# A change to a kernel

A Trainium2 kernel in Tile for eight cores. Each change is traced through the code before it is run; then its result is given, and at the end why.

## The inputs

From the reference program:

~~~python
D_MODEL = 1024
BATCH = 1
SEQ = 256
DEPTH = 2
HEAD_DIM = 64
ROPE_THETA = 10000.0
EPS = 1e-6
NEG = -1e30
TINY = 1e-30
FORCE_SCORE = 1e9
DIL_PAIRS = ((128, 1), (512, 4), (2048, 16))
N_DIL = 3
A_HEADS_PER_GROUP = 8
A_HEADS = N_DIL * A_HEADS_PER_GROUP
A_BLOCK = 128
A_OUT = A_HEADS_PER_GROUP * HEAD_DIM
B_Q_HEADS = 8
B_KV_HEADS = 2
B_GQA = B_Q_HEADS // B_KV_HEADS
CMP_LEN = 32
CMP_STRIDE = 16
CMP_HIDDEN = 256
SEL_LEN = 64
N_SELECT = 16
WIN = 512
B_BLOCK = 128
B_OUT = B_Q_HEADS * HEAD_DIM
D_FF = 2816
CONV_W = 3
A_QKV = 3 * A_HEADS * HEAD_DIM
B_QD = B_Q_HEADS * HEAD_DIM
B_KV = 3 * 2 * B_KV_HEADS * HEAD_DIM
B_GATE = 3 * B_Q_HEADS
MERGE = 2 * D_MODEL
N_IN = A_QKV + B_QD + B_KV + B_GATE + MERGE
IN_SPLITS = (A_QKV, A_QKV + B_QD, A_QKV + B_QD + B_KV, A_QKV + B_QD + B_KV + B_GATE)
kernel_name = 'hybrid_dilated_nsa_convffn'
_drawn_inputs = setup_float32
def setup_float32(seed: int = 0) -> dict:
    key = jax.random.key(0)
    ks = jax.random.split(key, 18)
    def nrm(k, shape, fan):
        return jax.random.normal(k, shape, jnp.float32) * fan ** -0.5
    def gain(k, shape):
        return 1.0 + 0.01 * jax.random.normal(k, shape, jnp.float32)
    return {
        'x': jax.random.normal(ks[0], (BATCH, SEQ, D_MODEL), jnp.float32),
        'norm_mix_g': gain(ks[1], (DEPTH, D_MODEL)),
        'w_in': nrm(ks[2], (DEPTH, D_MODEL, N_IN), D_MODEL),
        'a_q_g': gain(ks[3], (DEPTH, HEAD_DIM)),
        'a_k_g': gain(ks[4], (DEPTH, HEAD_DIM)),
        'b_q_g': gain(ks[5], (DEPTH, HEAD_DIM)),
        'b_k_g': gain(ks[6], (DEPTH, 3, HEAD_DIM)),
        'cmp_pos': 0.02 * jax.random.normal(ks[7], (DEPTH, 2, CMP_LEN, HEAD_DIM), jnp.float32),
        'cmp_w1': nrm(ks[8], (DEPTH, 2, CMP_LEN * HEAD_DIM, CMP_HIDDEN), CMP_LEN * HEAD_DIM),
        'cmp_w2': nrm(ks[9], (DEPTH, 2, CMP_HIDDEN, HEAD_DIM), CMP_HIDDEN),
        'w_proj_a': nrm(ks[10], (DEPTH, A_OUT, D_MODEL), A_OUT),
        'w_proj_b': nrm(ks[11], (DEPTH, B_OUT, D_MODEL), B_OUT),
        'w_out': nrm(ks[12], (DEPTH, D_MODEL, D_MODEL), D_MODEL),
        'norm_ffn_g': gain(ks[13], (DEPTH, D_MODEL)),
        'w_up': nrm(ks[14], (DEPTH, D_MODEL, 2 * D_FF), D_MODEL),
        'conv_w': nrm(ks[15], (DEPTH, CONV_W, D_FF), CONV_W),
        'conv_b': 0.01 * jax.random.normal(ks[16], (DEPTH, D_FF), jnp.float32),
        'w_down': nrm(ks[17], (DEPTH, D_FF, D_MODEL), D_FF),
    }
def setup_float32(seed=0):
    import zlib
    import numpy as np
    out = dict(_drawn_inputs(seed))
    spreads = {}
    factors = {'norm_mix_g': 8.0,
     'a_q_g': 8.0,
     'a_k_g': 8.0,
     'b_q_g': 8.0,
     'b_k_g': 8.0,
     'cmp_pos': 8.0,
     'norm_ffn_g': 5.255,
     'conv_b': 7.788}
    for name, (base, spread) in spreads.items():
        noise = np.random.default_rng([zlib.crc32(name.encode()), seed]).standard_normal(out[name].shape)
        drawn = base * np.exp(spread * noise) if base else spread * noise
        out[name] = __import__('jax').numpy.asarray(drawn.astype(out[name].dtype))
    for name, factor in factors.items():
        out[name] = (out[name] * factor).astype(out[name].dtype)
    return out
def setup_inputs():
    return {k: jnp.asarray(v).astype(jnp.bfloat16) for k, v in setup_float32(0).items()}
~~~

## The kernel

This version passes the check below. Parts that the changes do not touch are left out, as marked.

~~~python
import numpy as np
import concourse.bass as bass
from concourse import mybir
BF = mybir.dt.bfloat16
HF = mybir.dt.float16
F32 = mybir.dt.float32
I32 = mybir.dt.int32
ALU = mybir.AluOpType
ACTF = mybir.ActivationFunctionType
AX = mybir.AxisListType
ALL8 = ("core_a", "core_b", "hbm")
GROUPS = [list(range(8))]
NEG = -1e30
EPS = 1e-6
# ... lines 15 to 24 left out
def _host_tables():
# ... lines 26 to 39 left out
    add = [np.where(m, 0.0, NEG).astype(np.float32) for m in ms]
    qm = np.zeros((128, 4, 384), np.float32)
    km = np.zeros((128, 4, 384), np.float32)
# ... lines 43 to 54 left out
    valid = (q >= 31).astype(np.float32).reshape(2, 128).T
    return rope, ropec, qm, km, cq, ck, valid
def kernel(tc, ins, outs):
# ... lines 58 to 61 left out
    V, A, P, T, SP = nc.vector, nc.scalar, nc.gpsimd, nc.tensor, nc.sync
# ... lines 63 to 90 left out
    ):
        def ps(shape, dt=F32):
            return psp.tile(shape, dt, tag="ps", name="ps")
        def W(shape, dt, name, bufs=1):
            return wk.tile(shape, dt, tag=name, name=name, bufs=bufs)
        def C(shape, dt, name):
            return cst.tile(shape, dt, name=name)
        idb = C([128, 128], BF, "idb")
        idf = C([128, 128], F32, "idf")
        idh = C([128, 128], HF, "idh")
        R1 = C([32, 128], BF, "R1")
        R2 = C([24, 128], BF, "R2")
        xnat = wk.tile([128, 2, 1024], BF, tag="cr", name="xnat")
# ... lines 104 to 108 left out
        mhalf = C([128, 18], F32, "mhalf")
# ... lines 110 to 119 left out
        Wqk = C([128, 8, 9, 64], BF, "Wqk")
        Wv = C([128, 8, 320], BF, "Wv")
        Wc = C([128, 8, 2, 2, 64], BF, "Wc")
        W1 = C([128, 32, 64], BF, "W1")
        Wm = [C([128, 8, 2, 128], BF, f"Wm{l}") for l in range(2)]
        Wg = [C([128, 8, 24], BF, f"Wg{l}") for l in range(2)]
        W2 = [C([64, 8, 192], BF, f"W2{l}") for l in range(2)]
        Wp = [C([128, 8, 128], BF, f"Wp{l}") for l in range(2)]
        Wo = [C([128, 8, 128], BF, f"Wo{l}") for l in range(2)]
        Wu = [C([128, 8, 2, 352], BF, f"Wu{l}") for l in range(2)]
        Wd = [C([128, 3, 1024], BF, f"Wd{l}") for l in range(2)]
# ... lines 131 to 176 left out
        nT = C([128, 768], BF, "nT")
# ... lines 178 to 180 left out
        qZl = C([128, 4, 256], HF, "qZl")
        V.memset(qZ[:], 0.0)
        V.memset(qZl[:], 0.0)
        Wgt = C([128, 8, 3], BF, "Wgt")
# ... lines 185 to 187 left out
        PT = C([128, 5, 256], HF, "PT")
# ... lines 189 to 215 left out
        qm = C([128, 4, 384], BF, "qm")
        km = C([128, 4, 384], BF, "km")
        cq = C([128, 2, 16], BF, "cq")
        ck = C([128, 256], BF, "ck")
        valid = C([128, 2], F32, "valid")
        ohc = C([128, 128], BF, "ohc")
# ... lines 222 to 233 left out
        SP.dma_start(out=idf[:], in_=d_idf[:])
        gv = C([128, 16], F32, "gv")
        cvp = C([128, 24], F32, "cvp")
        cvh = C([128, 24], F32, "cvh")
        go = C([128, 4], F32, "go")
# ... lines 239 to 249 stand in the diff
        def warm(n):
            wp_ = ps([128, 256])
            for _ in range(n):
                T.matmul(wp_[:], lhsT=warm_src[:, 0:128], rhs=warm_src[:], start=True, stop=True)
# ... lines 254 to 263 left out
        def diag(rstd):
            dg = W([128, 2, 128], HF, "dg")
            for b in range(2):
                V.tensor_scalar(dg[:, b, :], idh[:], rstd[:, b:b + 1], None, ALU.mult)
            return dg
        def bcast_rows(rstd, dg=None):
            if dg is None:
# ... lines 271 to 277 stand in the diff
            ms = W([128, 2], F32, "ms", 2)
            rstd = W([128, 2], F32, "rstd", 2)
            V.tensor_scalar(ms[:], ss, 1.0 / 1024, EPS, ALU.mult, ALU.add)
            P.tensor_tensor(rstd[:], ms[:], mhalf[:, 0:2], ALU.pow)
            return ms, rstd
# ... lines 283 to 309 left out
        def fold_gates(l):
# ... lines 311 to 313 left out
            w3 = wgs[:].rearrange("p (k j) -> p k j", j=3)
            V.tensor_copy(Wgt[:, :, 0:2], w3[:, :, 1:3])
# ... lines 316 to 322 stand in the diff
            def send(dst, src, **kw):
                sem = sems.pop(0)
                inc = cc.remote_dma_broadcast_einops(dst[:], src[:], remote_sem=sem, **kw)
                return lambda: cc.wait_inc(sem, inc, acquire=[dst[:]])
            def xchg(dst, src, **kw):
                send(dst, src, **kw)()
# ... lines 329 to 357 left out
            x1g = None
            for l in range(2):
                hp = l == 0
                if hp:
                    pt = ps([128, 16], BF)
# ... lines 363 to 369 stand in the diff
                        xps.append(xp)
                        for k4 in range(4):
                            k = kk * 4 + k4
# ... lines 373 to 379 stand in the diff
                        V.tensor_scalar(hT[:, k, :], xT[:, k, :], gv[:, k:k + 1], None, ALU.mult)
                    for k in range(8):
                        V.scalar_tensor_tensor(hL[:, k, :], xT[:, k, :], gv[:, k:k + 1], hT[:, k, :], ALU.mult, ALU.subtract)
                    ssx = W([128, 2], F32, "ss")
                    jx = W([128, 1024], BF, "mt")
                    for b in range(2):
                        A.activation(jx[:], xnat[:, b, :], ACTF.Square, accum_out=ssx[:, b:b + 1])
# ... lines 387 to 397 stand in the diff
                if hp:
                    cr = W([128, 2, 9, 64], F32, "cr")
                    qh = W([128, 2, 9, 64], HF, "qh")
                    ql = W([128, 2, 9, 64], HF, "ql")
                else:
                    cr = W([128, 2, 9, 64], HF, "cr")
                    qh = W([128, 2, 9, 64], HF, "qh")
# ... lines 405 to 408 left out
                def proj(b, w):
                    h0, nh = 4 * w, 4 + w
                    raw[b, w] = ps([128, 256 + 64 * w])
                    n_ = 0
# ... lines 413 to 419 stand in the diff
                    r = raw[b, w][:].rearrange("p (h d) -> p h d", d=64)
                    s2 = W([128, 5, 64], F32 if hp else BF, "s2", 2)
                    A.activation(s2[:, 0:nh, :], r, ACTF.Square)
                    if not hp:
                        A.copy(r16[:, b, h0:h0 + nh, :], r)
                        r = r16[:, b, h0:h0 + nh, :]
                    V.reduce_sum(ssq[:, b, h0:h0 + nh], s2[:, 0:nh, :], axis=AX.X)
                    ta = W([128, 5, 64], F32 if hp else HF, "ta", 2)
                    tb = W([128, 5, 64], F32 if hp else HF, "tb", 2)
                    V.tensor_tensor(ta[:, 0:nh, :], r, tab[:, 0, b, h0:h0 + nh, :], ALU.mult)
                    for s in range(2):
                        V.tensor_tensor(tb[:, 0:nh, 32 * s:32 * s + 32], r[:, :, 32 * (1 - s):32 * (1 - s) + 32], tab[:, 1, b, h0:h0 + nh, 32 * s:32 * s + 32], ALU.mult)
                    (P if hp else V).tensor_tensor(cr[:, b, h0:h0 + nh, :], ta[:, 0:nh, :], tb[:, 0:nh, :], ALU.add)
                def cproj():
# ... lines 434 to 445 stand in the diff
                    return ph
                gg = W([128, 2, 4], F32, "gg")
                g0 = W([64, 30], F32, "g0")
                g1 = W([64, 30], F32, "g1")
                def gelu_a():
                    A.activation(g0[:], ph[:], ACTF.Square, bias=bi[:])
# ... lines 452 to 457 stand in the diff
                    V.scalar_tensor_tensor(hs[:, 0:30], g0[:], 1.0, g1[:], ALU.add, ALU.mult)
                    rx = send(evC[l], hs, repeat="R p f -> S p R f")
                    P.memset(Wp[0][:, 0, 0:1] if l == 0 else Wu[1][:, 0, 0, 0:1], 0.0)
                    if l == 0:
                        load_late0()
                        load_ffn(0)
                        load_q(1)
# ... lines 465 to 491 stand in the diff
                    bi = pos_bias(0)
# ... lines 493 to 499 stand in the diff
                    if b == 0:
                        V.tensor_tensor(dst[:, 0], cr[:, 0], rqb(0), ALU.mult)
                    else:
                        P.tensor_tensor(dst[:, 1, 4:9, :], cr[:, 1, 4:9, :], rq[:, 1, 4:9].unsqueeze(2).to_broadcast([128, 5, 64]), ALU.mult)
                        V.tensor_tensor(dst[:, 1, 0:4, :], cr[:, 1, 0:4, :], rq[:, 1, 0:4].unsqueeze(2).to_broadcast([128, 4, 64]), ALU.mult)
                for b in range(2):
                    rmul(cr if hp else qh, b)
# ... lines 507 to 529 stand in the diff
                            T.transpose(pq[:, j, bb * 128:(bb + 1) * 128], srcs[:, bb, c:c + 2, :].rearrange("p h d -> p (h d)"), idh[:])
                        for j, c in ((0, 4), (1, 6)):
# ... lines 532 to 537 stand in the diff
                A.copy(kT[:, 2, :], pl[:])
                if hp:
                    V.tensor_tensor(ql[:, 1], cr[:, 1], qh[:, 1], ALU.subtract)
                def smm(o, qi, j, qb, last):
                    T.matmul(o, lhsT=qZ[:, qi, qb * 128:qb * 128 + 128], rhs=kT[:, j, 0:128 * (qb + 1)], start=False, stop=last)
                smm(X0[:, 0, :], 0, 0, 0, False)
# ... lines 544 to 555 left out
                rc = W([64, 8, 15], HF, "rc")
                rct = W([64, 8, 15], HF, "rct")
# ... lines 558 to 563 stand in the diff
                T0 = ps([128, 2, 256])
                T.matmul(T0[:], lhsT=idb[:], rhs=km[:, 0:2, 0:256], start=True, stop=False)
                T.matmul(T0[:], lhsT=kT[:, 0, 0:128], rhs=qZ[:, 0:2, :], start=False, stop=False)
                V.tensor_reduce(out=mx[:, 0:1], in_=X0[:].rearrange("p a b -> p (a b)"), op=ALU.max, axis=AX.X)
                V.tensor_reduce(out=mx[:, 1:2], in_=X1[:].rearrange("p a b -> p (a b)"), op=ALU.max, axis=AX.X)
# ... lines 569 to 586 stand in the diff
                    for a_, q_ in tl:
                        T.matmul(T0[:], lhsT=a_[:, 0, 0:128], rhs=q_[:, 0:2, :], start=False, stop=False)
                def terms1(tl):
                    for a_, q_ in tl:
                        T.matmul(T1[:], lhsT=a_[:, 1, 0:128], rhs=q_[:, 2:4, :], start=False, stop=False)
# ... lines 592 to 595 left out
                def terms3(tl):
                    for a_, q_ in tl:
                        T.matmul(T3[:, 0:2, :], lhsT=a_[:, 0, 128:256], rhs=q_[:, 0:2, 128:256], start=False, stop=False)
                        T.matmul(T3[:, 2:4, :], lhsT=a_[:, 1, 128:256], rhs=q_[:, 2:4, 128:256], start=False, stop=False)
                if not hp:
                    T1 = ps([128, 2, 256])
                pn = ps([1, 256], BF)
                for b in range(2):
                    T.transpose(pn[:, b * 128:(b + 1) * 128], nm[:, b:b + 1], idb[:])
                if hp:
# ... lines 606 to 620 stand in the diff
                terms0(LO)
                T.matmul(T0[:], lhsT=ohc[:], rhs=nT[:, 0:256].unsqueeze(1).to_broadcast([128, 2, 256]), start=False, stop=True)
                A.activation(PT[:, 0:2, :], T0[:], ACTF.Exp, scale=0.125)
                A.copy(vcm[0:15, 0:64], pk[:, 64:128])
                T3 = ps([128, 4, 128])
                pnb = ps([1, 512], BF)
# ... lines 627 to 638 stand in the diff
                nk = 1
# ... lines 640 to 648 stand in the diff
                T.matmul(T3[:, 0:2, :], lhsT=ohc[:], rhs=nT[:, 128:256].unsqueeze(1).to_broadcast([128, 2, 128]), start=False, stop=False)
                T.matmul(T3[:, 2:4, :], lhsT=ohc[:], rhs=nT[:, 0:512].rearrange("p (a b) -> p a b", a=2)[:, :, 128:256], start=False, stop=True)
                A.activation(PT1[:, 0:4, :], T3[:], ACTF.Exp, scale=0.125)
                S4 = ps([128, 2, 15])
                T.matmul(S4[:], lhsT=idb[:], rhs=cq[:, :, 0:15], start=True, stop=False)
# ... lines 654 to 668 left out
                if hp:
                    T.matmul(stc[:], lhsT=kcT[:, 1, 0:15], rhs=qZ[:, 3, :], start=False, stop=False)
                    T.matmul(stc[:], lhsT=kcT[:, 0, 0:15], rhs=qZl[:, 3, :], start=False, stop=False)
                for b in range(2):
                    T.transpose(pnc[:, b * 128:(b + 1) * 128], nmc[:, b:b + 1], idb[:])
# ... lines 674 to 683 stand in the diff
                    for h in hs_:
                        items.append((PT[:, h, 128 * b:128 * b + 128], vv[:, 0, h, :]))
                        if b == 1:
                            items.append((PT1[:, h, :], vv[:, 1, h, :]))
# ... lines 688 to 696 stand in the diff
                    pvs(u, b, 0, (0, 1, 2))
# ... lines 698 to 724 stand in the diff
                if l == 0:
# ... lines 726 to 732 stand in the diff
                    V.tensor_copy(cvp[:], pcv[:])
                    pgo = ps([128, 32], BF)
                    T.transpose(pgo[:], gown_n[:], idb[0:32, 0:32])
                    V.tensor_copy(go[:], pgo[:, 0:4])
                    V.tensor_scalar(go5[:], go[:], 0.5, None, ALU.mult)
# ... lines 738 to 768 stand in the diff
                    load_c(1)
# ... lines 770 to 801 stand in the diff
                    zz = W([128, 256], F32, "zz", 2)
# ... lines 803 to 846 stand in the diff
                    rx_s()
                else:
# ... lines 849 to 862 stand in the diff
                        rx()
        for b, eng in ((0, SP), (1, A)):
            eng.dma_start(out=out[0, b * 128:(b + 1) * 128, :].rearrange("p (r d) -> p r d", d=128), in_=evZ[b][:])
~~~

## The check

Each version is built for the chip and then run in the instruction-level simulator with its race detector on. The run must end, and the outputs must be finite and agree with the reference within bounds. A version can fail by a data race, a semaphore race, a deadlock, NaN or inf, wrong values, a read of memory that it has not written, or a refusal by the build. The simulator fills memory that was never written with NaN and refuses most reads of bytes that still belong to an earlier tile. Tile gives a tile its slot at its first write; tiles of one tag take their slots in the order in which the code first writes them, while other ready work may be reordered; a deadlock over slots is found when the kernel is built.

## Change 1, to the kernel above

~~~diff
--- before.py
+++ after.py
@@ -239,11 +239,11 @@
         go5 = C([128, 4], F32, "go5")
         dgw = C([128, 2, 3, 3, 128], BF, "dgw")
         idh5 = C([128, 128], HF, "idh5")
-        evO = [C([128, 8, 256], HF, "evO")] * 2
-        evM = [C([128, 8, 256], HF, "evM")] * 2
-        evX = [C([128, 8, 256], HF, f"evX{l}") for l in range(2)]
-        evD = [C([128, 8, 256], HF, "evD")] * 2
-        evY = [C([128, 8, 256], HF, "evY0")]
+        evO = [[C([128, 8, 128], HF, f"evO{b}") for b in range(2)]] * 2
+        evM = [[C([128, 8, 128], HF, f"evM{b}") for b in range(2)]] * 2
+        evX = [[C([128, 8, 128], HF, f"evX{l}{b}") for b in range(2)] for l in range(2)]
+        evD = [[C([128, 8, 128], HF, f"evD{b}") for b in range(2)]] * 2
+        evY = [C([128, 8, 128], HF, f"evY{b}") for b in range(2)]
         evZ = [C([128, 8, 128], BF, f"evZ{b}") for b in range(2)]
         evC = [C([64, 8, 32], HF, f"evC{l}") for l in range(2)]
         evS = [C([128, 8, 2], F32, f"evS{l}") for l in range(3)]
@@ -271,7 +271,7 @@
                 dg = diag(rstd)
             pb = ps([128, 256])
             T.matmul(pb[:], lhsT=ones_h[:], rhs=dg[:].rearrange("p b c -> p (b c)"), start=True, stop=True)
-            rB = W([128, 256], F32, "rB", 2)
+            rB = W([128, 256], F32, "rB")
             A.copy(rB[:], pb[:])
             return rB
         def rstd_of(ss):
@@ -316,7 +316,7 @@
             V.tensor_copy(Wgt[:, :, 2:3], w3[:, :, 0:1])
         with tc.manual_schedule(), tc.collective(
             replica_groups=GROUPS,
-            shared_outs=[t[:] for t in evO[:1] + evM[:1] + evX + evD[:1] + evY + evZ + evC + evS],
+            shared_outs=[t[:] for t in evO[0] + evM[0] + evX[0] + evX[1] + evD[0] + evY + evZ + evC + evS],
             sems=26,
         ) as cc:
             sems = list(cc.sems)
@@ -363,7 +363,7 @@
                     T.transpose(pt[:], R1[0:16, :], idb[0:16, 0:16])
                     V.tensor_copy(gv[:], pt[:])
                     hT = W([128, 8, 256], HF, "hT")
-                    hL = W([128, 8, 256], HF, "dn")
+                    hL = W([128, 8, 256], HF, "tab1")
                     xps = []
                     for kk in range(2):
                         xp = ps([128, 4, 256], BF)
@@ -373,7 +373,7 @@
                             for b in range(2):
                                 T.transpose(xp[:, k4, b * 128:(b + 1) * 128], xnat[:, b, k * 128:(k + 1) * 128], idb[:])
                     warm(12)
-                    xT = W([128, 8, 256], BF, "tab1")
+                    xT = W([128, 8, 256], BF, "xT")
                     A.copy(xT[:, 0:4, :], xps[0][:])
                     V.tensor_copy(xT[:, 4:8, :], xps[1][:])
                     for k in range(8):
@@ -387,11 +387,19 @@
                     fold_gates(0)
                     ms, rstd = rstd_of(ssx[:])
                 else:
-                    hT, hL = evY[0], None
+                    hT, hL = None, None
                     ms, rstd = recv_stats(evS[1])
                 epm = W([128, 2], F32, "epm")
                 V.tensor_scalar(epm[:], ms[:], EPS, None, ALU.mult)
                 hr = W([128, 2], F32, "hr")
+                def tok(src, k, b):
+                    return src[:, k, b * 128:(b + 1) * 128] if hp else evY[b][:, k, :]
+                def mm_all(o, lhsT, k, last):
+                    if hp:
+                        T.matmul(o, lhsT=lhsT, rhs=hT[:, k, :], start=(k == 0), stop=last)
+                    else:
+                        for b in range(2):
+                            T.matmul(o[:, b * 128:(b + 1) * 128], lhsT=lhsT, rhs=evY[b][:, k, :], start=(k == 0 and b == 0), stop=(last and b == 1))
                 raw = {}
                 npass = 2 if hp else 1
                 ssq = W([128, 2, 9], F32, "ssq")
@@ -413,7 +421,7 @@
                     for ip in range(npass):
                         src = hT if ip == 0 else hL
                         for k in range(8):
-                            T.matmul(raw[b, w][:], lhsT=src[:, k, b * 128:(b + 1) * 128], rhs=Wqk[:, k, h0:h0 + nh, :].rearrange("p h d -> p (h d)"), start=(n_ == 0), stop=(n_ == 8 * npass - 1))
+                            T.matmul(raw[b, w][:], lhsT=tok(src, k, b), rhs=Wqk[:, k, h0:h0 + nh, :].rearrange("p h d -> p (h d)"), start=(n_ == 0), stop=(n_ == 8 * npass - 1))
                             n_ += 1
                 def post(b, w):
                     h0, nh = 4 * w, 4 + w
@@ -434,12 +442,11 @@
                     pc = ps([128, 2, 256])
                     for h in range(2):
                         for k in range(8):
-                            T.matmul(pc[:, h, :], lhsT=Wc[:, k, h].rearrange("p j d -> p (j d)"), rhs=hT[:, k, :], start=(k == 0), stop=(k == 7))
+                            mm_all(pc[:, h, :], Wc[:, k, h].rearrange("p j d -> p (j d)"), k, k == 7)
                     return pc
                 def scale_c():
                     V.tensor_tensor(tC[:], pc[:], rB[:].unsqueeze(1).to_broadcast([128, 2, 256]), ALU.mult)
-                def hidden():
-                    ph = ps([64, 30])
+                def hidden(ph):
                     tCv = tC[:].rearrange("p h (b s) -> p h b s", s=16)
                     for p_ in range(32):
                         T.matmul(ph[:], lhsT=W1[:, p_, :], rhs=tCv[:, :, p_ // 16:p_ // 16 + 15, p_ % 16], start=(p_ == 0), stop=(p_ == 31))
@@ -452,6 +459,8 @@
                     V.tensor_scalar(g1[:], ph[:], bi[:], None, ALU.add)
                     V.tensor_scalar(g0[:], g0[:], 0.044715, 1.0, ALU.mult, ALU.add)
                     V.tensor_tensor(g0[:], g0[:], g1[:], ALU.mult)
+                    if hp:
+                        A.copy(qh[:, 1], cr[:, 1])
                     A.activation(g0[:], g0[:], ACTF.Tanh, scale=0.7978845608028654)
                     V.tensor_scalar(g1[:], g1[:], 0.5, None, ALU.mult)
                 def gelu_b():
@@ -465,27 +474,31 @@
                     else:
                         load_ffn(1)
                     return rx
-                def vproj(b):
-                    t = ps([128, 323])
-                    for k in range(8):
-                        T.matmul(t[:, 0:320], lhsT=hT[:, k, b * 128:(b + 1) * 128], rhs=Wv[:, k, :], start=(k == 0), stop=(k == 7))
-                    for k in range(8):
-                        T.matmul(t[:, 320:323], lhsT=hT[:, k, b * 128:(b + 1) * 128], rhs=Wgt[:, k, :], start=(k == 0), stop=(k == 7))
+                pvs_ = {}
+                def vproj_mm(b, k0, k1):
+                    if b not in pvs_:
+                        pvs_[b] = ps([128, 323])
+                    t = pvs_[b]
+                    for k in range(k0, k1):
+                        T.matmul(t[:, 0:320], lhsT=tok(hT, k, b), rhs=Wv[:, k, :], start=(k == 0), stop=False)
+                        T.matmul(t[:, 320:323], lhsT=tok(hT, k, b), rhs=Wgt[:, k, :], start=False, stop=(k == 7))
+                def vproj_out(b):
+                    t = pvs_[b]
                     A.activation(vv[:, b, :, 0:64], t[:, 0:320].rearrange("p (h d) -> p h d", d=64), ACTF.Copy, scale=rstd[:, b:b + 1])
                     A.activation(gg[:, b, 1:4], t[:, 320:323], ACTF.Tanh, scale=hr[:, b:b + 1])
-                proj(0, 0)
-                if not hp:
-                    dg = diag(rstd)
-                post(0, 0)
-                proj(1, 0)
-                post(1, 0)
-                proj(0, 1)
-                post(0, 1)
-                if hp:
-                    dg = diag(rstd)
-                V.tensor_scalar(hr[:], rstd[:], 0.5, None, ALU.mult)
-                proj(1, 1)
-                post(1, 1)
+                V.memset(gg[:, :, 0:1], 1.0)
+                order = ((0, 0), (1, 0), (0, 1), (1, 1)) if hp else ((0, 0), (0, 1), (1, 0), (1, 1))
+                for i_, (b, w) in enumerate(order):
+                    proj(b, w)
+                    if i_ == (2 if hp else 0):
+                        if hp:
+                            post(b, w)
+                        dg = diag(rstd)
+                        V.tensor_scalar(hr[:], rstd[:], 0.5, None, ALU.mult)
+                        if not hp:
+                            post(b, w)
+                    else:
+                        post(b, w)
                 rB = bcast_rows(rstd, dg)
                 pc = cproj()
                 if hp:
@@ -493,7 +506,18 @@
                 for b in range(2):
                     V.tensor_scalar(ssq[:, b, :], ssq[:, b, :], 1.0 / 64, epm[:, b:b + 1], ALU.mult, ALU.add)
                 scale_c()
-                ph = hidden()
+                ph_ = ps([64, 30])
+                pq, pk_, pl = ps([128, 2, 256], HF), ps([128, 2, 256], HF), ps([128, 256], HF)
+                X0 = ps([128, 3, 128])
+                X1 = ps([128, 2, 256])
+                X2 = ps([128, 2, 256])
+                X3 = ps([128, 512])
+                T.matmul(X0[:], lhsT=idb[:], rhs=qm[:, 0:3, 0:128], start=True, stop=False)
+                T.matmul(X1[:], lhsT=idb[:], rhs=qm[:, 0:2, 128:384], start=True, stop=False)
+                T.matmul(X2[:], lhsT=idb[:], rhs=qm[:, 2:4, 128:384], start=True, stop=False)
+                ph = hidden(ph_)
+                T.matmul(X3[:, 0:384], lhsT=idb[:], rhs=qm[:, 3, :], start=True, stop=False)
+                T.matmul(X3[:, 384:512], lhsT=idb[:], rhs=qm[:, 3, 0:128], start=False, stop=False)
                 rq = newton(ssq, [128, 2, 9], "rq", F32 if hp else HF)
                 rqb = lambda b: rq[:, b, :].unsqueeze(2).to_broadcast([128, 9, 64])
                 def rmul(dst, b):
@@ -507,23 +531,14 @@
                 if hp:
                     A.copy(qh[:, 0], cr[:, 0])
                 gelu_a()
-                if hp:
-                    A.copy(qh[:, 1], cr[:, 1])
                 rx_c = gelu_b()
                 if hp:
                     tabc = build_tabc(0)
                     V.tensor_tensor(ql[:, 0], cr[:, 0], qh[:, 0], ALU.subtract)
-                pq, pk_, pl = ps([128, 2, 256], HF), ps([128, 2, 256], HF), ps([128, 256], HF)
-                X0 = ps([128, 3, 128])
-                X1 = ps([128, 2, 256])
-                X2 = ps([128, 2, 256])
-                X3 = ps([128, 512])
-                T.matmul(X0[:], lhsT=idb[:], rhs=qm[:, 0:3, 0:128], start=True, stop=False)
-                T.matmul(X1[:], lhsT=idb[:], rhs=qm[:, 0:2, 128:384], start=True, stop=False)
-                T.matmul(X2[:], lhsT=idb[:], rhs=qm[:, 2:4, 128:384], start=True, stop=False)
-                T.matmul(X3[:, 0:384], lhsT=idb[:], rhs=qm[:, 3, :], start=True, stop=False)
-                T.matmul(X3[:, 384:512], lhsT=idb[:], rhs=qm[:, 3, 0:128], start=False, stop=False)
-                vproj(0)
+                vproj_mm(0, 0, 8)
+                vproj_out(0)
+                V.tensor_scalar(gg[:, 0, :], gg[:, 0, :], 0.5, 0.5, ALU.mult, ALU.add)
+                V.tensor_tensor(gg[:, 0, 3:4], gg[:, 0, 3:4], valid[:, 0:1], ALU.mult)
                 def tp(srcs, pq, pk_, pl):
                     for bb in range(2):
                         for j, c in ((0, 0), (1, 2)):
@@ -532,6 +547,7 @@
                             T.transpose(pk_[:, j, bb * 128:(bb + 1) * 128], srcs[:, bb, c:c + 2, :].rearrange("p h d -> p (h d)"), idh[:])
                         T.transpose(pl[:, bb * 128:(bb + 1) * 128], srcs[:, bb, 7:9, :].rearrange("p h d -> p (h d)"), idh[:])
                 tp(qh, pq, pk_, pl)
+                vproj_mm(1, 0, 5)
                 A.copy(kT[:, 0:2, :], pk_[:])
                 V.tensor_copy(qZ[0:64, 0:4:2, :], pq[0:64])
                 V.tensor_copy(qZ[64:128, 1:4:2, :], pq[64:128])
@@ -558,6 +574,13 @@
                 P.tensor_scalar(rct[:], evC[l][:, :, 0:15], e2t[:, 0:1], None, ALU.mult)
                 P.tensor_scalar(rc[:], evC[l][:, :, 15:30], e2t[:, 1:2], None, ALU.mult)
                 P.tensor_tensor(rc[:], rc[:], rct[:], ALU.add)
+                vproj_mm(1, 5, 8)
+                if hp:
+                    kTl = W([128, 3, 256], HF, "kTl")
+                    pq2, pk2, pl2 = ps([128, 2, 256], HF), ps([128, 2, 256], HF), ps([128, 256], HF)
+                    tp(ql, pq2, pk2, pl2)
+                    A.copy(kTl[:, 0:2, :], pk2[:])
+                    A.copy(kTl[:, 2, :], pl2[:])
                 pk = ps([15, 192])
                 for r in range(8):
                     T.matmul(pk[:], lhsT=rc[:, r, :], rhs=W2[l][:, r, :], start=(r == 0), stop=(r == 7))
@@ -569,18 +592,19 @@
                 V.tensor_reduce(out=mx[:, 2:4], in_=X2[:], op=ALU.max, axis=AX.X)
                 V.tensor_scalar(nm[:, 0:1], mx[:, 0:1], -1.0, None, ALU.mult)
                 V.tensor_scalar(nm[:, 1:2], mx[:, 1:2], mx[:, 2:3], -1.0, ALU.max, ALU.mult)
-                if hp:
-                    kTl = W([128, 3, 256], HF, "kTl")
-                    pq2, pk2, pl2 = ps([128, 2, 256], HF), ps([128, 2, 256], HF), ps([128, 256], HF)
-                    tp(ql, pq2, pk2, pl2)
-                    A.copy(kTl[:, 0:2, :], pk2[:])
-                    A.copy(qZl[0:64, 0:4:2, :], pq2[0:64])
-                    A.copy(qZl[64:128, 1:4:2, :], pq2[64:128])
-                    A.copy(kTl[:, 2, :], pl2[:])
+                kss = W([15, 1], F32, "kss")
+                rk = W([15, 1], F32, "rk")
+                kj = W([15, 64], F32, "kj")
+                A.activation(kj[:], pk[:, 0:64], ACTF.Square, accum_out=kss[:])
+                V.tensor_scalar(kss[:], kss[:], 1.0 / 64, EPS, ALU.mult, ALU.add)
+                P.tensor_tensor(rk[:], kss[:], mhalf[0:15, 0:1], ALU.pow)
                 V.tensor_reduce(out=mx[:, 4:5], in_=X3[:, 0:128], op=ALU.max, axis=AX.X)
                 V.tensor_reduce(out=mx[:, 5:6], in_=X3[:, 384:512], op=ALU.max, axis=AX.X)
                 V.tensor_reduce(out=mx[:, 6:7], in_=X3[:, 128:384], op=ALU.max, axis=AX.X)
                 V.tensor_scalar(nm[:, 2:6], mx[:, 3:7], -1.0, None, ALU.mult)
+                if hp:
+                    V.tensor_copy(qZl[0:64, 0:4:2, :], pq2[0:64])
+                    V.tensor_copy(qZl[64:128, 1:4:2, :], pq2[64:128])
                 HI = [(kT, qZ)]
                 LO = [(kT, qZl), (kTl, qZ)] if hp else []
                 def terms0(tl):
@@ -606,15 +630,9 @@
                     T1 = ps([128, 2, 256])
                 T.matmul(T1[:], lhsT=idb[:], rhs=km[:, 2:4, 0:256], start=True, stop=False)
                 terms1(HI)
-                kss = W([15, 1], F32, "kss")
-                rk = W([15, 1], F32, "rk")
-                kj = W([15, 64], F32, "kj")
                 ka = W([15, 64], F32, "ka")
                 kb = W([15, 64], F32, "kb")
-                A.activation(kj[:], pk[:, 0:64], ACTF.Square, accum_out=kss[:])
                 A.copy(nT[0:1, 0:256], pn[:])
-                V.tensor_scalar(kss[:], kss[:], 1.0 / 64, EPS, ALU.mult, ALU.add)
-                P.tensor_tensor(rk[:], kss[:], mhalf[0:15, 0:1], ALU.pow)
                 V.tensor_tensor(ka[:], pk[:, 0:64], tabc[:, 0, :], ALU.mult)
                 V.tensor_tensor(kb[:], pk[:, 128:192], tabc[:, 1, :], ALU.mult)
                 V.tensor_tensor(ka[:], ka[:], kb[:], ALU.add)
@@ -627,12 +645,6 @@
                 T2 = ps([128, 384])
                 for i, c in enumerate((3, 2, 4, 5)):
                     T.transpose(pnb[:, i * 128:(i + 1) * 128], nm[:, c:c + 1], idb[:])
-                V.tensor_copy(nT[0:1, 256:768], pnb[:])
-                T.matmul(T3[:], lhsT=idb[:], rhs=km[:, :, 256:384], start=True, stop=False)
-                terms3(HI)
-                terms1(LO)
-                T.matmul(T1[:], lhsT=ohc[:], rhs=nT[:, 0:512].rearrange("p (a b) -> p a b", a=2), start=False, stop=True)
-                A.activation(PT[:, 2:4, :], T1[:], ACTF.Exp, scale=0.125)
                 kh = W([15, 2, 2, 64], HF, "kh")
                 kab = ka[:].unsqueeze(1).to_broadcast([15, 2, 64])
                 V.tensor_scalar(kh[:, 0], kab, rk[:], None, ALU.mult)
@@ -640,9 +652,15 @@
                 if hp:
                     nk = 2
                     V.scalar_tensor_tensor(kh[:, 1], kab, rk[:], kh[:, 0], ALU.mult, ALU.subtract)
+                V.tensor_copy(nT[0:1, 256:768], pnb[:])
+                T.matmul(T3[:], lhsT=idb[:], rhs=km[:, :, 256:384], start=True, stop=False)
+                terms3(HI)
                 pkt = ps([128, 2, 16], HF)
                 for i in range(nk):
                     T.transpose(pkt[:, i, 0:15], kh[:, i].rearrange("p a d -> p (a d)"), idh[0:15, 0:15])
+                terms1(LO)
+                T.matmul(T1[:], lhsT=ohc[:], rhs=nT[:, 0:512].rearrange("p (a b) -> p a b", a=2), start=False, stop=True)
+                A.activation(PT[:, 2:4, :], T1[:], ACTF.Exp, scale=0.125)
                 kcT = W([128, 2, 16], HF, "kcT")
                 V.tensor_copy(kcT[:, 0:nk, 0:15], pkt[:, 0:nk, 0:15])
                 terms3(LO)
@@ -674,10 +692,9 @@
                 V.tensor_copy(nTc[0:1, :], pnc[:])
                 T.matmul(stc[:], lhsT=ohc[:, 0:15], rhs=nTc[:], start=False, stop=True)
                 A.activation(PTc[0:15, :], stc[:], ACTF.Exp, scale=0.125)
-                vproj(1)
-                V.memset(gg[:, :, 0:1], 1.0)
-                V.tensor_scalar(gg[:], gg[:], 0.5, 0.5, ALU.mult, ALU.add)
-                V.tensor_tensor(gg[:, :, 3], gg[:, :, 3], valid[:], ALU.mult)
+                vproj_out(1)
+                V.tensor_scalar(gg[:, 1, :], gg[:, 1, :], 0.5, 0.5, ALU.mult, ALU.add)
+                V.tensor_tensor(gg[:, 1, 3:4], gg[:, 1, 3:4], valid[:, 1:2], ALU.mult)
                 us_ = []
                 def pvs(u, b, i, hs_):
                     items = []
@@ -688,9 +705,9 @@
                     for n, (lt, rt) in enumerate(items):
                         T.matmul(u[:, i, :], lhsT=lt, rhs=rt, start=(n == 0), stop=(n == len(items) - 1))
                 osb = W([128, 2, 128], HF, "osb")
-                rs_ = W([128, 2, 4], F32, "rs_")
-                gw = W([128, 2, 4], F32, "gw")
-                t1 = W([128, 2, 64], F32, "t1")
+                rs_ = [W([128, 4], F32, f"rs_{b}") for b in range(2)]
+                gw = [W([128, 4], F32, f"gw{b}") for b in range(2)]
+                t1 = [W([128, 64], F32, f"t1{b}") for b in range(2)]
                 for b in range(2):
                     u = ps([128, 4, 65])
                     us_.append(u)
@@ -698,27 +715,42 @@
                     pvs(u, b, 1, (3,))
                     pvs(u, b, 2, (4,))
                     T.matmul(u[:, 3, :], lhsT=PTc[:, b * 128:(b + 1) * 128], rhs=vcm[:], start=True, stop=True)
-                    V.tensor_scalar(rs_[:, b, :], u[:, :, 64], 1e-30, None, ALU.max)
-                V.reciprocal(rs_[:], rs_[:])
-                V.tensor_tensor(gw[:], rs_[:], gg[:], ALU.mult)
-                po = ps([128, 256], HF)
-                oT = W([128, 256], HF, "oT")
-                for b in range(2):
-                    A.activation(osb[:, b, 0:64], us_[b][:, 0, 0:64], ACTF.Copy, scale=gw[:, b, 0:1])
-                for i in (1, 2, 3):
-                    for b in range(2):
-                        if i == 1:
-                            V.tensor_scalar(t1[:, b, :], us_[b][:, 1, 0:64], gw[:, b, 1:2], None, ALU.mult)
-                        else:
-                            V.scalar_tensor_tensor(t1[:, b, :] if i == 2 else osb[:, b, 64:128], us_[b][:, i, 0:64], gw[:, b, i:i + 1], t1[:, b, :], ALU.mult, ALU.add)
-                for b in range(2):
-                    T.transpose(po[:, b * 128:(b + 1) * 128], osb[:, b, :], idh[:])
-                V.tensor_copy(oT[:], po[:])
-                rx_o = send(evO[l], oT, repeat="R p f -> S p R f")
+                def f_max(b):
+                    V.tensor_scalar(rs_[b][:], us_[b][:, :, 64], 1e-30, None, ALU.max)
+                def f_rec(b):
+                    V.reciprocal(rs_[b][:], rs_[b][:])
+                def f_gw(b):
+                    V.tensor_tensor(gw[b][:], rs_[b][:], gg[:, b, :], ALU.mult)
+                    A.activation(osb[:, b, 0:64], us_[b][:, 0, 0:64], ACTF.Copy, scale=gw[b][:, 0:1])
+                def f_t(b, i):
+                    if i == 1:
+                        V.tensor_scalar(t1[b][:], us_[b][:, 1, 0:64], gw[b][:, 1:2], None, ALU.mult)
+                    else:
+                        V.scalar_tensor_tensor(t1[b][:] if i == 2 else osb[:, b, 64:128], us_[b][:, i, 0:64], gw[b][:, i:i + 1], t1[b][:], ALU.mult, ALU.add)
+                f_max(0)
+                f_max(1)
+                f_rec(0)
+                f_rec(1)
+                f_gw(0)
+                f_gw(1)
+                f_t(0, 1)
+                f_t(1, 1)
+                f_t(0, 2)
+                f_t(1, 2)
+                f_t(0, 3)
+                f_t(1, 3)
                 pm = ps([128, 2, 256])
-                for j in range(2):
-                    for k in range(8):
-                        T.matmul(pm[:, j, :], lhsT=Wm[l][:, k, j, :], rhs=hT[:, k, :], start=(k == 0), stop=(k == 7))
+                for k in range(8):
+                    mm_all(pm[:, 0, :], Wm[l][:, k, 0, :], k, k == 7)
+                rx_o = []
+                for b in range(2):
+                    po = ps([128, 128], HF)
+                    oT = W([128, 128], HF, f"oT{b}")
+                    T.transpose(po[:], osb[:, b, :], idh[:])
+                    V.tensor_copy(oT[:], po[:])
+                    rx_o.append(send(evO[l][b], oT, repeat="R p f -> S p R f"))
+                for k in range(8):
+                    mm_all(pm[:, 1, :], Wm[l][:, k, 1, :], k, k == 7)
                 mt = W([128, 2, 256], F32, "mt")
                 V.tensor_tensor(mt[:], pm[:], rB[:].unsqueeze(1).to_broadcast([128, 2, 256]), ALU.mult)
                 A.activation(mt[:], mt[:], ACTF.Tanh, scale=0.5)
@@ -726,7 +758,7 @@
                     pxo = ps([128, 256], BF)
                     for b in range(2):
                         T.transpose(pxo[:, b * 128:(b + 1) * 128], xown_n[:, b, :], idb[:])
-                    xown = W([128, 256], F32, "xown", 2)
+                    xown = W([128, 256], F32, "xown")
                     V.tensor_copy(xown[:], pxo[:])
                     pcv = ps([128, 24], BF)
                     T.transpose(pcv[:], R2[:], idb[0:24, 0:24])
@@ -738,31 +770,40 @@
                     V.tensor_scalar(cvh[:], cvp[:], 0.5, None, ALU.mult)
                 xg = W([128, 256], F32, "xg")
                 A.activation(xg[:], xown[:], ACTF.Copy, scale=go[:, 2 + l:3 + l])
-                rx_o()
-                pab = [ps([128, 256]), ps([128, 256])]
-                for j in range(2):
-                    for r in range(8):
-                        T.matmul(pab[j][:], lhsT=Wp[l][64 * j:64 * j + 64, r, :], rhs=evO[l][64 * j:64 * j + 64, r, :], start=(r == 0), stop=(r == 7))
-                    V.scalar_tensor_tensor(mt[:, j, :], mt[:, j, :], 1.0, pab[j][:], ALU.add, ALU.mult)
-                mx_ = W([128, 256], HF, "mixed")
-                V.tensor_tensor(mx_[:], mt[:, 0, :], mt[:, 1, :], ALU.add)
-                rx_m = send(evM[l], mx_, repeat="R p f -> S p R f")
+                for rx in rx_o:
+                    rx()
+                hb = lambda b: slice(b * 128, b * 128 + 128)
+                rx_m = []
+                for b in range(2):
+                    pab = ps([128, 2, 128])
+                    for j in range(2):
+                        for r in range(8):
+                            T.matmul(pab[:, j, :], lhsT=Wp[l][64 * j:64 * j + 64, r, :], rhs=evO[l][b][64 * j:64 * j + 64, r, :], start=(r == 0), stop=(r == 7))
+                    mx_ = W([128, 128], HF, f"mixed{b}")
+                    V.scalar_tensor_tensor(mt[:, :, hb(b)], mt[:, :, hb(b)], 1.0, pab[:], ALU.add, ALU.mult)
+                    V.tensor_tensor(mx_[:], mt[:, 0, hb(b)], mt[:, 1, hb(b)], ALU.add)
+                    rx_m.append(send(evM[l][b], mx_, repeat="R p f -> S p R f"))
                 for m in range(3):
                     for i in range(3):
                         c_ = 8 * m + 3 * l + i
                         V.tensor_scalar(dgw[:, l, m, i, :], idb[:], cvp[:, c_:c_ + 1], None, ALU.mult)
-                warm(16)
-                rx_m()
-                px = ps([128, 256])
-                for r in range(8):
-                    T.matmul(px[:], lhsT=Wo[l][:, r, :], rhs=evM[l][:, r, :], start=(r == 0), stop=(r == 7))
-                x1 = W([128, 256], F32, "x1", 2)
-                xs = W([128, 256], HF, "xs", 2)
-                V.scalar_tensor_tensor(xs[:], px[:], go5[:, 2 + l:3 + l], xg[:], ALU.mult, ALU.add)
-                rx_x = send(evX[l], xs, repeat="R p f -> S p R f")
-                V.scalar_tensor_tensor(x1[:], px[:], 0.5, xown[:], ALU.mult, ALU.add)
+                warm(8)
+                for rx in rx_m:
+                    rx()
+                x1 = W([128, 256], F32, "x1")
+                rx_x = []
+                for b in range(2):
+                    px = ps([128, 128])
+                    for r in range(8):
+                        T.matmul(px[:], lhsT=Wo[l][:, r, :], rhs=evM[l][b][:, r, :], start=(r == 0), stop=(r == 7))
+                    xs = W([128, 128], HF, f"xs{b}")
+                    V.scalar_tensor_tensor(xs[:], px[:], go5[:, 2 + l:3 + l], xg[:, hb(b)], ALU.mult, ALU.add)
+                    rx_x.append(send(evX[l][b], xs, repeat="R p f -> S p R f"))
+                    V.scalar_tensor_tensor(x1[:, hb(b)], px[:], 0.5, xown[:, hb(b)], ALU.mult, ALU.add)
                 warm(5)
                 rx_s = send_stats(x1[:], evS[0 if l == 0 else 2])
+                for rx in rx_x:
+                    rx()
                 if l == 0:
                     P.memset(Wqk[:, 0, 4, 0:1], 0.0)
                     load_k(1)
@@ -770,32 +811,43 @@
                     load_v(1)
                     x1g = W([128, 256], F32, "x1g")
                     A.activation(x1g[:], x1[:], ACTF.Copy, scale=go[:, 1:2])
-                warm(6)
-                rx_x()
                 rx_s()
                 h2 = evX[l]
                 _, rstd2 = recv_stats(evS[0 if l == 0 else 2])
                 if l == 0:
                     tab = build_tabs(1)
-                act = W([128, 3, 256], HF, "qT")
+                act = W([128, 3, 256], HF, "act")
                 NN = (128, 128, 96)
-                def up(m, j):
+                def up(pp_, m, j, b):
                     n = NN[m]
-                    pp_ = ps([128, 256])
                     for k in range(8):
-                        T.matmul(pp_[0:n, :], lhsT=Wu[l][:, k, j, 128 * m:128 * m + n], rhs=h2[:, k, :], start=(k == 0), stop=(k == 7))
-                    return pp_
-                pgs = [up(0, 0)]
-                rB2 = bcast_rows(rstd2)
-                pgs += [up(m, 0) for m in (1, 2)]
+                        T.matmul(pp_[0:n, hb(b)], lhsT=Wu[l][:, k, j, 128 * m:128 * m + n], rhs=h2[b][:, k, :], start=(k == 0), stop=(k == 7))
+                pgs = [ps([128, 256]) for m in range(3)]
+                for m in range(3):
+                    up(pgs[m], m, 0, 0)
+                rB2 = None
+                for m in range(3):
+                    up(pgs[m], m, 0, 1)
+                    if m == 0:
+                        rB2 = bcast_rows(rstd2)
                 for m in range(3):
                     V.tensor_tensor(gss[m][0:NN[m], 2:258], pgs[m][0:NN[m], :], rB2[0:NN[m], :], ALU.mult)
+                pds = {}
+                def down(b, q, m):
+                    n = NN[m]
+                    if m == 0:
+                        pds[b, q] = ps([128, 4, 128])
+                    for s_ in range(4):
+                        T.matmul(pds[b, q][:, s_, :], lhsT=Wd[l][0:n, m, 128 * (4 * q + s_):128 * (4 * q + s_) + 128], rhs=act[0:n, m, hb(b)], start=(m == 0 and s_ == 0), stop=(m == 2 and s_ == 3))
+                DN = ((0, 0), (0, 1), (1, 0), (1, 1))
                 for m in range(3):
                     n = NN[m]
                     pcn = ps([128, 256])
                     for i in range(3):
                         T.matmul(pcn[0:n, :], lhsT=dgw[0:n, l, m, i, 0:n], rhs=gss[m][0:n, i:i + 256], start=(i == 0), stop=(i == 2))
-                    pu = up(m, 1)
+                    pu = ps([128, 256])
+                    up(pu, m, 1, 0)
+                    up(pu, m, 1, 1)
                     cb = 8 * m + 6 + l
                     th = W([128, 256], F32, "th", 2)
                     A.activation(th[0:n, :], pcn[0:n, :], ACTF.Tanh, scale=0.5, bias=cvh[0:n, cb:cb + 1])
@@ -803,44 +855,41 @@
                     V.scalar_tensor_tensor(zz[0:n, :], pcn[0:n, :], cvp[0:n, cb:cb + 1], rB2[0:n, :], ALU.add, ALU.mult)
                     V.scalar_tensor_tensor(zz[0:n, :], th[0:n, :], 1.0, zz[0:n, :], ALU.add, ALU.mult)
                     V.tensor_tensor(act[0:n, m, :], pu[0:n, :], zz[0:n, :], ALU.mult)
-                dn = W([128, 8, 256], HF, "dn")
-                pds = []
-                def down(s, m):
-                    n = NN[m]
-                    T.matmul(pds[s][:], lhsT=Wd[l][0:n, m, 128 * s:128 * s + 128], rhs=act[0:n, m, :], start=(m == 0), stop=(m == 2))
-                for s in range(5):
-                    pds.append(ps([128, 256]))
-                    down(s, 0)
-                    down(s, 1)
-                for s in range(8):
-                    if s >= 5:
-                        pds.append(ps([128, 256]))
-                        down(s, 0)
-                        down(s, 1)
-                    down(s, 2)
-                    if s % 2:
-                        V.tensor_copy(dn[:, s, :], pds[s][:])
+                for m in range(2):
+                    for b, q in DN:
+                        down(b, q, m)
+                dn = [W([128, 8, 128], HF, f"dn{b}") for b in range(2)]
+                rx_d = []
+                for b, q in DN:
+                    down(b, q, 2)
+                    if q:
+                        V.tensor_copy(dn[b][:, 4:8, :], pds[b, q][:])
+                        rx_d.append(send(evD[l][b], dn[b], rearrange="R p S f -> S p R f"))
                     else:
-                        A.copy(dn[:, s, :], pds[s][:])
-                rx_d = send(evD[l], dn, rearrange="R p S f -> S p R f")
+                        A.copy(dn[b][:, 0:4, :], pds[b, q][:])
                 if l == 0:
                     tabc = build_tabc(1)
                     fold_gates(1)
                     bi = pos_bias(1)
                     warm(8)
-                    rx_d()
-                    py = ps([128, 256])
-                    for r in range(8):
-                        T.matmul(py[:], lhsT=idh[:], rhs=evD[l][:, r, :], start=(r == 0), stop=(r == 7))
-                    ys = W([128, 256], HF, "ys")
-                    V.scalar_tensor_tensor(ys[:], py[:], go5[:, 1:2], x1g[:], ALU.mult, ALU.add)
-                    rx_y = send(evY[0], ys, repeat="R p f -> S p R f")
-                    xown = W([128, 256], F32, "xown", 2)
-                    V.scalar_tensor_tensor(xown[:], py[:], 0.5, x1[:], ALU.mult, ALU.add)
+                    for rx in rx_d:
+                        rx()
+                    xo2 = W([128, 256], F32, "xown")
+                    rx_y = []
+                    for b in range(2):
+                        py = ps([128, 128])
+                        for r in range(8):
+                            T.matmul(py[:], lhsT=idh[:], rhs=evD[l][b][:, r, :], start=(r == 0), stop=(r == 7))
+                        ys = W([128, 128], HF, f"ys{b}")
+                        V.scalar_tensor_tensor(ys[:], py[:], go5[:, 1:2], x1g[:, hb(b)], ALU.mult, ALU.add)
+                        rx_y.append(send(evY[b], ys, repeat="R p f -> S p R f"))
+                        V.scalar_tensor_tensor(xo2[:, hb(b)], py[:], 0.5, x1[:, hb(b)], ALU.mult, ALU.add)
+                    xown = xo2
                     warm(5)
                     rx_s = send_stats(xown[:], evS[1])
-                    warm(6)
-                    rx_y()
+                    warm(3)
+                    for rx in rx_y:
+                        rx()
                     P.memset(Wm[1][:, 0, 0, 0:1], 0.0)
                     load_m(1)
                     load_post(1)
@@ -849,14 +898,14 @@
                     V.tensor_scalar(idh5[:], idh[:], 0.5, None, ALU.mult)
                     pf = [ps([128, 128]) for _ in range(2)]
                     for b in range(2):
-                        T.matmul(pf[b][:], lhsT=x1[:, b * 128:(b + 1) * 128], rhs=idf[:], start=True, stop=False)
-                    rx_d()
-                    for b in range(2):
-                        for r in range(8):
-                            T.matmul(pf[b][:], lhsT=evD[l][:, r, b * 128:(b + 1) * 128], rhs=idh5[:], start=False, stop=(r == 7))
+                        T.matmul(pf[b][:], lhsT=x1[:, hb(b)], rhs=idf[:], start=True, stop=False)
+                    for rx in rx_d:
+                        rx()
                     fs = [W([128, 128], BF, f"fs{b}") for b in range(2)]
                     rxs = []
                     for b in range(2):
+                        for r in range(8):
+                            T.matmul(pf[b][:], lhsT=evD[l][b][:, r, :], rhs=idh5[:], start=False, stop=(r == 7))
                         V.tensor_copy(fs[b][:], pf[b][:])
                         rxs.append(send(evZ[b], fs[b], repeat="R p d -> S p R d"))
                     for rx in rxs:
~~~

### Trace

1. Hunks in order.
- evO, evM, evX, evD, evY become pairs of [128,8,128] tiles; `shared_outs` follows.
- rB goes to one buffer; hL moves to tag "tab1", xT to "xT".
- `tok`, `mm_all`: layer 1 reads evY[b] in place of hT.
- vproj is split into `vproj_mm` and `vproj_out`, both groups in one bank.
- Projection order and hr move in layer 1.
- The X0..X3 mask matmuls and `ph_` move ahead of `hidden`.
- tp(ql), the kss/rk chain, the qZl copies, kh and pkt move.
- gg, rs_, gw, t1 are handled per half; oT, mixed, xs, ys, dn are sent per half.
- pab becomes one [128,2,128] tile per half in place of two tiles.
- up/down are rewritten with four [128,4,128] pds tiles; xown and x1 go to one buffer; rx waits become loops.

2. Space. Each ev pair holds 2 x 2 KiB where one 4 KiB tile stood, and dn0/dn1 do the same. xT adds 4 KiB and act at most 1.5 KiB. rB, xown and x1 drop 1 KiB each and xs drops 512 B. Growth is at most 2 KiB, and the total cannot be formed from what is printed.

3. One-buffer tags. xown: the old tile is read by `xg` and by both `x1[:, hb(b)]` lines, all before `xo2` is first written. x1: layer 0's last readers are x1g and xo2, before layer 1. rB: its readers are scale_c and `mt`, both ahead of rB2. hL in tab1 is last read by proj(1,1), long before `build_tabs(1)`. No cycle arises.

4. Semaphores. Visible sends per layer: C 1, O 2, M 2, X 2, D 2, so 9 and 18 in all. Y adds 2 and Z adds 2, making 22. Three send_stats, if one each, make 25 of `sems=26`. Lines 329 to 357 are left out, so a further xchg cannot be counted; the printed part fits.

5. Reuse across layers and cores. evO[1] is evO[0]. Could a peer write layer 1 halves over layer 0 data still being read? Each core's pab matmuls read evO[b] before its evM[b] send, and every core waits for both evM halves before it goes on. evM is read before the evX send, and layer 0's evD before the evY send. Each half has its own semaphore and wait, so these orders hold.

6. `vproj_mm`, one bank, 323 fp32. At k=0 `t[:, 0:320]` with start=True clears the bank's bits; `t[:, 320:323]` with start=False then meets clear bits and overwrites. k=4 adds to both; k=7 adds and stops. The Trainium skill's PSUM page gives this very idiom: first_mm only on the first matmul, disjoint columns. Splitting at k=5 puts only other banks in between. The outcome is right.

7. `mm_all`, layer 1: start only at k=0, b=0; columns 128:256 at k=0, b=1 meet clear bits; k=7, b=1 stops. For h=1 of pc, or `pm[:, 1, :]`, the new start clears bits of a finished group and leaves its data. `down`: m=0, s_=0 starts and s_=1..3 overwrite; m=2, s_=3 stops. `up`: b=1 restarts after all eight k of b=0 for that tile. All sums are sound.

8. PSUM slots, taking eight banks. Before tp: X0..X3 and pvs_[0], then pq, pk_, pl make 8; `vproj_mm(1, 0, 5)` takes the bank that the `vproj_out(0)` reads free, issued earlier. Layer 0 later: X0..X3, pvs_[1], pq2, pk2, pl2 make at most 8; pk and T0 can take pk2's and pl2's banks after the kTl copies. pq2 stays until the V copies, which wait only on reductions and kss. kss waits on pk, and pk waits on rc and at most pk2's bank, neither behind that V queue. pn can then take X0's bank. No deadlock in the printed lines.

9. First reads. `hr` is written at i_=2 (or 0 in layer 1), before vproj_out. `gg[:, :, 0:1]` is memset to 1, and 0.5 + 0.5 keeps it at 1. `qh[:, 1]` is copied in gelu_a after both rmul calls, before tp(qh). `gg[:, 1]` is completed before f_gw(1). rk and kss are tiled before their use. All new names have writers.

10. pab. Old: `pab = [ps([128, 256]), ps([128, 256])]`, a bank for each j. New: `pab = ps([128, 2, 128])`, 1024 bytes, one bank. Matmul j=0: `Wp[l][64 * j:64 * j + 64, r, :]` is partitions 0:64, K=64, row tile 0. Matmul j=1 is partitions 64:128, row tile 64. Both write all 128 output partitions, j=0 to columns 0:128 and j=1 to 128:256 of the same bank.
- For b=0: r=0..7 of j=0, then r=0..7 of j=1 with no engine wait between; the same for b=1.
- Is queue order enough? The Trainium skill's TensorE page says that matmuls on distinct row groups run concurrently, and its PSUM page says that different row tiles may not access one bank at the same time, that software must synchronise them, and that a write pair raises PSUM_COLLISION at four or more columns. Here there are 128.
- Disjoint columns do not help, since the collision is per bank x quadrant. Tile orders two TensorE instructions by queue only, which leaves out exactly this case.
- The only consumer, `V.scalar_tensor_tensor(mt[:, :, hb(b)], ...)`, waits for both and separates nothing between j=0 r=7 and j=1 r=0.

11. Remaining places. The other shared banks use operands that start at partition 0: X and T tiles 128 rows, pk 64 rows, down 128 or 96 rows, u 128 rows. qZ is zero-padded to 128 rows. pab is the only pair of row tiles in one bank. `pf[b]` mixes fp32 and fp16 operands but with 128 rows each. Operands of the new V and A lines read PSUM once each.

12. Weighing. Arithmetic, slots and exchange order hold in the printed lines. The pab conflict stands on every schedule, since nothing between the two row tiles' matmuls orders them, and it is met in layer 0. The forecast is a PSUM bank conflict reported as a data race. The remaining doubt is whether the detector models row-tile concurrency; if it does not, the values come out right.

Verdict before the run: it fails with a data race (chance of passing: 27 in 100).

### Result

The version failed with a data race.

~~~text
concourse.bass_interp.WorkerRaceCondition: Worker process crashed during simulation: 1 (exit code 1), 2 (exit code 1), 4 (exit code 1), 8 (exit code 1)
Worker 1 raised bass_rust.PsumBankConflict: PSUM bank conflict (core 0): PE WRITE(ps_931) and the earlier PE WRITE(ps_931) both use PSUM bank 2, partitions 0-31, and nothing orders them: the earlier instruction is PE instruction #686 and engine PE is only synchronized with PE instructions through #644. PSUM collision: two Tensor Engine matmuls from different row tiles (stationary operands at SBUF partitions 0 and 64, tiling mode 64x128) write the same PSUM bank quadrant (partitions 0-127 and 0-127) without ordering. The PE array runs different row tiles of one tiling mode concurrently; on trn2 [cut]
Prior Instruction I-939 :  PE Matmult out=[dt.float32@ps_931_set:[[256, 128], [1, 128]]] in=[dt.float16@evO0_246_set+896:[[1024, 64], [1, 128]], dt.bfloat16@Wp0_141_set+896:[[1024, 64], [1, 128]]] start_tensor_calc=False stop_tensor_calc=True tile_size=(64, 128) tile_position=(0, 0) ldweights=False  layer=timed_kernel
Current Instruction I-940 :  PE Matmult out=[dt.float32@ps_931_set+128:[[256, 128], [1, 128]]] in=[dt.float16@evO0_246_set+65536:[[1024, 64], [1, 128]], dt.bfloat16@Wp0_141_set+65536:[[1024, 64], [1, 128]]] start_tensor_calc=True stop_tensor_calc=False tile_size=(64, 128) tile_position=(64, 0) ldweights=False  layer=timed_kernel
Prior Instruction Traceback:
File "kernel.py", line 781, in kernel
T.matmul(pab[:, j, :], lhsT=Wp[l][64 * j:64 * j + 64, r, :], rhs=evO[l][b][64 * j:64 * j + 64, r, :], start=(r == 0), stop=(r == 7))
Current Instruction Traceback:
File "kernel.py", line 781, in ti
~~~

## Trying a fix

Step 10 found it: I-939 is `j=0`, `r=7` (offset 896) at `tile_position=(0, 0)`, and I-940 is `j=1`, `r=0` at `(64, 0)`, both in ps_931, bank 2. Each `j` needs its own PSUM tile, still per half; the message's explanation is cut.

~~~diff
--- before.py
+++ after.py
@@ -776,10 +776,10 @@
                 rx_m = []
                 for b in range(2):
-                    pab = ps([128, 2, 128])
+                    pab = [ps([128, 128]), ps([128, 128])]
                     for j in range(2):
                         for r in range(8):
-                            T.matmul(pab[:, j, :], lhsT=Wp[l][64 * j:64 * j + 64, r, :], rhs=evO[l][b][64 * j:64 * j + 64, r, :], start=(r == 0), stop=(r == 7))
+                            T.matmul(pab[j][:], lhsT=Wp[l][64 * j:64 * j + 64, r, :], rhs=evO[l][b][64 * j:64 * j + 64, r, :], start=(r == 0), stop=(r == 7))
+                        V.scalar_tensor_tensor(mt[:, j, hb(b)], mt[:, j, hb(b)], 1.0, pab[j][:], ALU.add, ALU.mult)
                     mx_ = W([128, 128], HF, f"mixed{b}")
-                    V.scalar_tensor_tensor(mt[:, :, hb(b)], mt[:, :, hb(b)], 1.0, pab[:], ALU.add, ALU.mult)
                     V.tensor_tensor(mx_[:], mt[:, 0, hb(b)], mt[:, 1, hb(b)], ALU.add)
                     rx_m.append(send(evM[l][b], mx_, repeat="R p f -> S p R f"))
~~~

Two live tiles never share a bank, so `j=0` and `j=1` now write different banks, and each tile has a Vector reader that its slot's next writer waits for. The halves take four PSUM tiles in place of two, at a point where no other printed tile must stay live, so no slot deadlock is expected. SBUF is unchanged. The run stopped in layer 0, so a fault in the later exchanges or in layer 1 may still be hidden. Chance of passing: 79 in 100.

The patched version passed the check.

The patched version passed, so the collision at `pab` is gone and no later fault hid behind it; it was not run on a chip. The patch cures the fault: each row tile writes its own bank, and no order is added between them. It gives up the single Vector instruction per half that read both `j` and the one-bank `pab`; the halves and their separate sends stay. The printed lines show no other place to mend.

## Why change 1 failed

The deciding rule is in both the message and the Trainium skill's PSUM page: different row tiles may not write one bank at the same time, and software must keep them apart; disjoint columns do not help. Before the change, `pab = [ps([128, 256]), ps([128, 256])]` gave each row tile its own bank.

A chip would be harmed: the skill page reports such a pair as measured, error 1004 at four or more fp32 columns per matmul, and here there are 128.

The trace in hindsight. The forecast was right. Step 10 decided it and holds. The result settles step 12's doubt: the detector does model row-tile concurrency.

One item of step 1 is false: only the X0, X1 and X2 mask matmuls move ahead of `hidden`, while both X3 matmuls follow `ph = hidden(ph_)`; the forecast does not rest on it. In step 5, "every core waits for both evM halves before it goes on" is too strong: a wait holds that core's later uses of the acquired buffer, not all of its later work. The order between cores comes from the data: each evO half is read before the evM half computed from it is sent, and each evM half before the evX half computed from it is sent.

Step 2 could form no space total, and step 4's count of three stats semaphores rested on left-out lines; the build reached simulation, so neither refused it. The patched version's pass bears out both, and the slots of step 8.

To carry over. When two PSUM tiles are merged into one to save a bank or an instruction, check the start partitions of the stationary operands writing it: matmuls from different row tiles of one tiling mode (here 0 and 64) that write the same bank quadrant need separate banks, or a wait or an explicit drain between them.
